# A change to a kernel

A Trainium2 kernel in raw Bass. Each change is traced through the code before it is run; then its result is given, and at the end why.

## The inputs

From the reference program:

~~~python
D_MODEL = 1024
BATCH = 1
SEQ = 512
DEPTH = 1
POOL_WINDOWS = (2, 4, 8, 16)
POOL_GROUPS = len(POOL_WINDOWS)
POOL_WIDTH = D_MODEL
POOL_GROUP = POOL_WIDTH // POOL_GROUPS
SGU_CHUNK = 128
SGU_WIDTH = D_MODEL
SGU_HEADS = 8
SGU_HEAD_DIM = SGU_WIDTH // SGU_HEADS
N_BRANCHES = 2
IN_WIDTH = POOL_WIDTH + 2 * SGU_WIDTH + N_BRANCHES * D_MODEL
D_FF = 2816
CONV_WIDTH = 3
PLE_DIM = 256
EPS = 1e-6
DEPTH_2 = 2
N_MIXERS = 2
A_HEADS = 16
A_KV_HEADS = 2
A_HEAD_DIM = 64
WINDOW = 128
BLOCK = 128
NUM_BUCKETS = 32
MAX_DISTANCE = 128
B_HEADS = 16
Q_LORA = 256
KV_LORA = 128
QK_NOPE = 64
QK_ROPE = 32
V_DIM = 64
ROPE_BASE = 10000.0
NEG = -1e30
N_A_LAYERS = (DEPTH_2 + 1) // 2
N_B_LAYERS = DEPTH_2 // 2
A_IN_COLS = (A_HEADS + 2 * A_KV_HEADS) * A_HEAD_DIM
B_IN_COLS = Q_LORA + KV_LORA + QK_ROPE
_drawn_inputs = setup_inputs
def setup_inputs(seed=0):
    out = dict(first_inputs(seed))
    for name, value in second_inputs(seed + 1).items():
        if name != "x":
            out[name + "_2"] = value
    return out
def setup_inputs(seed=0):
    import zlib
    import numpy as np
    out = dict(_drawn_inputs(seed))
    spreads = {}
    factors = {'sgu_norm': 8.0,
     'b_spatial': 3.188,
     'conv_b': 3.411,
     'ple_norm': 6.614,
     'a_q_gain_2': 6.822,
     'a_k_gain_2': 6.367,
     'a_sinks_2': 3.137,
     'b_q_norm_2': 8.0,
     'b_kv_norm_2': 5.158,
     'b_q_gain_2': 8.0,
     'b_k_gain_2': 7.998}
    for name, (base, spread) in spreads.items():
        noise = np.random.default_rng([zlib.crc32(name.encode()), seed]).standard_normal(out[name].shape)
        drawn = base * np.exp(spread * noise) if base else spread * noise
        out[name] = __import__('jax').numpy.asarray(drawn.astype(out[name].dtype))
    for name, factor in factors.items():
        out[name] = (out[name] * factor).astype(out[name].dtype)
    return out
~~~

## The kernel

This version passes the check below. Parts that the changes do not touch are left out, as marked.

~~~python
import math
from contextlib import ExitStack
import numpy as np
import concourse.bass as bass
from concourse import mybir
F32 = mybir.dt.float32
F32R = mybir.dt.float32r
BF16 = mybir.dt.bfloat16
I32 = mybir.dt.int32
ALU = mybir.AluOpType
ACT = mybir.ActivationFunctionType
AX = mybir.AxisListType
T, D, DFF = 512, 1024, 2816
EPS = 1e-6
# ... lines 15 to 26 left out
        self.events, self.vacant, self.latest, self.final = {}, {}, {}, False
    def at(self, name):
        if name in self.events:
            return self.events[name]
        assert not self.final, name
        return None, 0
# ... lines 33 to 40 left out
    def up(self, *names, free=None):
        self.n += self.step
        event = (self.sem, self.n)
        if not self.table.final:
            for name in names:
                assert name not in self.table.events, name
                self.table.events[name] = event
            for name in free if isinstance(free, list) else [free] if free else []:
                self.table.vacant.setdefault(name, []).append(event)
        self.table.latest[self.engine] = event
        return self.sem, self.step
# ... lines 52 to 54 left out
    def wait_ge(self, sem, value):
        if value and self.known.get(sem.name, 0) < value:
            self.known[sem.name] = value
            self.e.wait_ge(sem, value)
# ... lines 59 to 65 left out
        self.slots, self.home, self.before = list(slots), home, before
        self.holder, self.i = [None] * len(slots), -1
    def take(self, name):
        assert name not in self.home, name
        self.i = (self.i + 1) % len(self.slots)
        self.home[name], self.before[name] = self.slots[self.i], self.holder[self.i]
        self.holder[self.i] = name
        return name
    def part(self, k):
        other = Ring(self.slots[-k:], self.home, self.before)
        other.holder = self.holder[-k:]
        self.slots, self.holder, self.i = self.slots[:-k], self.holder[:-k], -1
        return other
# ... lines 79 to 90 left out
    def square(src, k, c0, w=256):
# ... lines 92 to 95 left out
        for h, (c0, n) in enumerate(THIRDS):
# ... lines 97 to 134 left out
        tiles.append(("bg", i, [(0, 2, 384, a["b_w_uq_2"][0][:, 384 * i:384 * i + 384]),
                                (768, 1, 512, a["b_w_ukv_2"][0][:, 512 * i:512 * i + 512])]))
# ... lines 137 to 142 left out
def order(tiles):
    steps, home, before = [], {}, {}
    banks, tmps = Ring(range(8), home, before), Ring(range(3), home, before)
# ... lines 146 to 149 left out
    def do(*step):
        steps.append(step)
# ... lines 152 to 159 left out
    def next_tile(name, i, ahead=2):
        n = now["use"]
        assert tiles[n][0:2] == (name, i), (tiles[n][0:2], name, i)
        now["use"] += 1
        while now["split"] <= min(n + ahead, NW - 1):
            split()
            load()
        return n
# ... lines 168 to 178 left out
    def dense(names, n, K, src, vi=0, base=0, kw=0, scaled=False, wide=False, ring=None):
        ready = hkeys() if src == "H" else pkeys()
# ... lines 181 to 191 left out
    def scale(names):
# ... lines 193 to 227 left out
    def norm_begin_twice(nver, R):
# ... lines 229 to 238 left out
        def third():
# ... lines 240 to 253 left out
        for h, (c0, n) in enumerate(THIRDS):
# ... lines 255 to 505 left out
def out_partial(name, src, bases, keys, ring, next_tile, norm_step, add_x, do, after=None, sums=None, late=8):
    units = [(j, c) for j in range(4) for c in range(8)]
    held = {}
    def run(n):
        for j, c in units[:n]:
            base = bases[j % len(bases)]
            if c == 0:
                held[j] = next_tile(name, j, 1)
            b = ring.take((name, j, c))
            do("dense", b, held[j], 0, 2, src, keys(), base, c)
            norm_step()
            add_x(c, b, 1.0)
            if j == 3:
                if after:
                    after(c)
                if c < late:
                    sums(c)
            if c == 7:
                do("used", held[j])
        del units[:n]
    return run
def attend_a_order(steps, banks, tmps, next_tile, norm_step, hkeys, pv, xv, h_new, h_pair, stats, add_x, do, dense):
# ... lines 528 to 547 left out
            do("used", tile[g])
# ... lines 549 to 569 left out
    def attended(c):
        q = 8 + c % 4
        pv[q] += 1
        do("pair", q, pv[q], "bank", ("a_o", c), ("a_v", 2 * c + 1), ("ao", (c - 4) // 2, 7) if c > 3 else None)
# ... lines 574 to 585 left out
    scored, turned, summed = banks.part(2), banks.part(2), banks.part(1)
    LT, LV, LO = 2, 3, 7
    out_units = out_partial("ao", "P", [8, 10], lambda: [("p", q, pv[q]) for q in range(16)], banks, next_tile,
                            norm_step, add_x, do, lambda c: h_pair(c, "ffn_norm2_2", 0), lambda c: stats(c, "s1"))
    for i in range(16 + LV):
# ... lines 591 to 609 left out
        if i >= LV:
            values(i - LV)
# ... lines 612 to 614 left out
        if i >= LV and (i - LV) % 2:
            attended((i - LV) // 2)
        if i >= LO:
            out_units(2)
        if i == 11:
            h_new("s1")
    for ring in (scored, turned, summed, products[0]):
        banks.join(ring)
    out_units(32)
def attend_b_order(banks, tmps, next_tile, norm_step, hkeys, h_new, h_pair, stats, add_x, do):
    do("b_begin")
    def latent(i, n):
        banks.take(("b_c", i))
        tmps.take(("t_bc", i))
        do("b_latent", i, n, hkeys())
        norm_step()
    n = next_tile("bkv", 0)
    latent(2, n)
    banks.take(("b_kr",))
# ... lines 634 to 657 stand in the diff
        if (u, g % 2) == (1, 1):
# ... lines 659 to 668 stand in the diff
        if c % 4 == 0:
            tile["out"] = next_tile("bo", (i, c // 4), 1)
        b = ("bo", i, c)
        banks.take(b)
        do("b_out", b, tile["out"], i, c)
        add_x(c, b, 1.0)
        if i:
            h_pair(c, "ffn_norm2_2", 8)
# ... lines 677 to 731 stand in the diff
    h_new("s3")
    for ring in (scored, turned, summed):
        banks.join(ring)
    tmps.join(third)
# ... lines 736 to 741 left out
def build(nc, a, out, ctx):
# ... lines 743 to 746 left out
    at, maybe = table.at, table.maybe
# ... lines 748 to 751 left out
    steps, home, before = order(tiles)
# ... lines 753 to 762 left out
    ident, ones = sb("ident", [128, 128]), sb("ones", [128, 128])
# ... lines 764 to 771 left out
    sm = sb("sm", [128, 320])
    ropt = sb("ropt", [128, 8, 64])
    smi = sb("smi", [128, 4], I32)
    nt = sb("nt", [128, 32])
# ... lines 776 to 778 left out
    gq_a, gk_a, gq_b, gk_b = sm[:, 5:6], sm[:, 6:7], sm[:, 7:8], sm[:, 8:9]
    lo = sm[:, 9:10]
    mhalf, most = sm[:, 11:12], sm[:, 12:13]
# ... lines 782 to 785 left out
    rs4 = sm[:, 132:136]
    kr2 = sm[:, 136:140]
    mneg, sums, small = sm[:, 160:192], sm[:, 192:224], sm[:, 224:320]
    BS = nc.dram_tensor("bias_scratch", (16, 4, 128, 256), F32, kind="Internal").ap()
    PS = nc.dram_tensor("pos_scratch", (T + 128,), I32, kind="Internal").ap()
    bank_full = signal("pe", "s_bank_full")
    w_hi, pair_hi, act_out = signal("act", "s_w_hi"), signal("act", "s_pair_hi"), signal("act", "s_act_out")
    w_lo, pair_lo, dve_out = signal("dve", "s_w_lo"), signal("dve", "s_pair_lo"), signal("dve", "s_dve_out")
    x_new = signal("dve", "s_x_new")
    w_lo_pool, pool_out = signal("pool", "s_w_lo_pool"), signal("pool", "s_pool_out")
    landed = {n: signal("dma", "d_" + n, 16) for n in (
        "x0", "x1", "par", "sm", "pos", "pos2", "rb", "ws", "p", "fill", "bw", "out", "bias0", "bias1", "raw0", "raw1")}
    def f(ap):
        return ap.bitcast(F32)
    def bank(name):
        return BANK[home[name]][:, :]
    def tmp(name):
        return TMP[:, home[name], 16:528]
# ... lines 804 to 844 left out
    SEG = [(0, 128), (128, 384), (384, 640), (640, 896)]
# ... lines 846 to 858 left out
    v_scale, v_shift, y_scale = pkf[:, 0:16], pkf[:, 16:32], pkf[:, 32:48]
    lat, lat2, rs4sq = pkf[:, 48:56], pkf[:, 56:64], pkf[:, 64:68]
    fac = [pkf[:, 112 + 16 * x:128 + 16 * x] for x in range(2)]
    ss, ny_v, ny_y = ([pkf[:, z + 16 * x:z + 16 + 16 * x] for x in range(2)] for z in (144, 208, 240))
    nmax = [pkf[:, 72 + 4 * x:76 + 4 * x] for x in range(2)]
    qts = [x.rearrange("p (n h d) -> p n h d", n=4, h=2) for x in (mflat(0, 3)[:, 0:768], mflat(0, 3)[:, 768:1536])]
    kts = [x.rearrange("p (n h d) -> p n h d", n=4, h=2) for x in (mflat(3, 6)[:, 0:768], mflat(3, 6)[:, 768:1536])]
    QK = [[(Hh[:, 4 + 2 * x + e, :], Hl[:, 4 + 2 * x + e, :]) for e in range(2)] for x in range(2)]
    PT = [[[pflat(W, 1536 + 1280 * y + z0, 1536 + 1280 * y + z1) for W in (Ph, Pl)]
# ... lines 868 to 877 left out
    sc_b = 96 ** -0.5
# ... lines 879 to 891 left out
    def pe_program(pe):
        mm, turn = pe.e.matmul, pe.e.transpose
# ... lines 894 to 897 left out
        def vacant(name):
            for event in vacated(name):
                pe.wait_ge(*event)
            return bank(name)
        def four(o, src, part=128):
            for n in range(4):
                last = turn(o[0:part, 128 * n:128 * n + 128], src(n), ident[:, :])
            return last
# ... lines 906 to 913 left out
        for kind, *s in steps:
# ... lines 915 to 945 left out
            elif kind == "dense_wide":
                names, n, vi, K, src, keys, base, c0 = s
# ... lines 948 to 1052 left out
            elif kind == "a_k_turn":
# ... lines 1054 to 1056 left out
                four(o, lambda n: kd[:, n, g, :, :].rearrange("p u d -> p (u d)")).then_inc(*bank_full.up(("a_kt", g)))
            elif kind == "a_q_turn":
# ... lines 1059 to 1061 left out
                four(o, lambda n: qt[:, n, 128 * hp:128 * hp + 128]).then_inc(*bank_full.up(("a_qt", g, hp)))
            elif kind == "a_scores":
# ... lines 1064 to 1069 left out
                for m in range(2):
# ... lines 1071 to 1075 left out
                    ins.then_inc(*bank_full.up(("a_s", h, m)))
            elif kind == "a_turns":
# ... lines 1078 to 1084 left out
                ins.then_inc(*bank_full.up(("a_t", h, m)))
            elif kind == "a_values":
# ... lines 1087 to 1098 left out
                ins.then_inc(*bank_full.up(("a_v", h)))
            elif kind == "b_latent":
# ... lines 1101 to 1104 left out
                cc = slice(0, 128) if i == 2 else slice(128 * i, 128 * i + 128)
# ... lines 1106 to 1108 left out
                ins.then_inc(*bank_full.up(("b_c", i)))
            elif kind == "b_kr":
                n, keys = s
                wh, wl = weights(n, 0)
                o = vacant(("b_kr",))
                for k in range(8):
                    pe.wait_ge(*at(keys[k]))
                    ins = mm3(o[0:32, :], wh[:, k, 128:160], wl[:, k, 128:160], Hh[:, k, :], Hl[:, k, :], k == 0, k == 7)
# ... lines 1117 to 1129 stand in the diff
                o = vacant(("b_krt",))
                pe.wait_ge(*at("b_kr_raw"))
                for n in range(4):
                    ins = turn(o[:, 32 * n:32 * n + 32], tmp(("t_kr",))[0:32, 128 * n:128 * n + 128], ident[0:32, 0:32])
                ins.then_inc(*bank_full.up(("b_krt",), free=("t_kr",)))
            elif kind == "b_unit":
# ... lines 1136 to 1140 left out
                    ins = project(o, weights(n, 0), 192 * x, 192, (2 * half, 2 * half + 1), 256, 2, (Ph, Pl),
                                  [("b_cT", 0), ("b_cT", 1)])
                else:
                    ins = project(o, weights(n, 1), 256 * x, 256, (2 * half, 2 * half + 1), 256, 1,
# ... lines 1145 to 1158 stand in the diff
                o = vacant(("b_s", h, part))
                pe.wait_ge(*at(("b_qT", h)))
                pe.wait_ge(*at(("b_kT", h)))
                for n, z in PARTS_B[part]:
                    L, qs = 128 * (n + 1), slice(128 * n, 128 * n + 128)
                    mm(o[:, z:z + L], ql[0:96, qs], kh[0:96, 0:L], start=True, stop=False)
                    mm(o[:, z:z + L], qh[0:96, qs], kl[0:96, 0:L], start=False, stop=False)
                    ins = mm(o[:, z:z + L], qh[0:96, qs], kh[0:96, 0:L], start=False, stop=True)
                ins.then_inc(*bank_full.up(("b_s", h, part)))
            elif kind == "b_turns":
                h, part = s
                E = EB[h % 3]
                o = vacant(("b_t", h, part))
                pe.wait_ge(*at(("b_scaled", h)))
                for i, (j, n) in enumerate(TURNED_B[part]):
                    ins = turn(o[:, 128 * i:128 * i + 128], E[n][:, 128 * j:128 * j + 128], ident[:, :])
                ins.then_inc(*bank_full.up(("b_t", h, part), free=[("t_e", 2), ("t_e", 3)] if (h, part) == (14, 2) else ()))
            elif kind == "b_values":
# ... lines 1177 to 1191 left out
                ins.then_inc(*bank_full.up(("b_v", h)))
            elif kind == "b_out":
# ... lines 1194 to 1202 left out
                ins.then_inc(*bank_full.up(b))
    def act_program(act):
        run = act.e.activation
        def vacant(name):
            for event in vacated(name):
                act.wait_ge(*event)
            return tmp(name)
# ... lines 1210 to 1212 left out
        for kind, *s in steps:
            if kind == "mark":
                table.alias((s[0], "act"), "act")
            elif kind == "split":
                n, _ = s
                for i, (x, y) in enumerate(halves(n)):
                    act.wait_ge(*at(("raw", n)))
                    if n > 2:
                        act.wait_ge(*at(("used", n - 3)))
# ... lines 1222 to 1289 left out
            elif kind == "v":
# ... lines 1291 to 1294 left out
                for q in range(2):
                    ins = run(vv[:, 256 * q:256 * q + 256], o[:, 256 * q:256 * q + 256], ACT.Gelu,
                              scale=rs4[:, 2 * half + q:2 * half + q + 1])
# ... lines 1298 to 1363 left out
            elif kind == "a_kv":
# ... lines 1365 to 1369 left out
                act.wait_ge(*at(("rs4", "a")))
# ... lines 1371 to 1376 left out
                ins.then_inc(*pair_hi.up(("a_v_hi", half)))
            elif kind == "a_q_out":
# ... lines 1379 to 1382 left out
                run(sq, o, ACT.Square, scale=rs4[:, b:b + 1]).then_inc(*act_out.up(("a_qsq", g, b)))
                if g:
                    act.wait_ge(*at(("a_qt", g - 1, 1)))
                run(qt[:, b, :], o, ACT.Copy, scale=rs4[:, b:b + 1]).then_inc(
                    *act_out.up(("a_q", g, b), free=("aq", g, b)))
            elif kind == "a_k_turn":
                g, = s
                act.wait_ge(*at(("a_kt", g)))
                run(Ph[:, g, :], bank(("a_kt", g)), ACT.Copy, scale=gk_a8).then_inc(*pair_hi.up(("a_kT_hi", g)))
            elif kind == "a_q_turn":
# ... lines 1393 to 1397 left out
                run(QT[c % 4][0], bank(("a_qt", g, hp)), ACT.Copy, scale=gq_a).then_inc(*pair_hi.up(("a_qT_hi", c)))
            elif kind == "a_exp":
# ... lines 1400 to 1405 left out
                run(es, nm, ACT.Exp, bias=sinkc[:, h:h + 1]).then_inc(*act_out.up(("a_exp", h)))
            elif kind == "a_pt":
# ... lines 1408 to 1412 left out
                run(Ph[:, q, 0:w], bank(("a_t", h, m))[:, 0:w], ACT.Copy).then_inc(*pair_hi.up(("a_pt_hi", h, m)))
            elif kind == "b_begin":
                all_gone(("norm", "b"))
            elif kind == "b_latent":
                i, _, _ = s
                g = gain("b_q_norm_2", i) if i < 2 else gain("b_kv_norm_2", 0)
                sq = vacant(("t_bc", i))
                act.wait_ge(*at(("b_c", i)))
                run(Ph[:, i, :], bank(("b_c", i)), ACT.Copy, scale=g).then_inc(*pair_hi.up(("b_cT_hi", i)))
                run(sq, bank(("b_c", i)), ACT.Square).then_inc(*act_out.up(("b_csq", i)))
            elif kind == "b_kr":
# ... lines 1424 to 1429 stand in the diff
                for n in range(4):
                    ins = run(kr[:, n, :], bank(("b_krt",))[:, 32 * n:32 * n + 32], ACT.Copy, scale=rs4[:, n:n + 1])
                ins.then_inc(*act_out.up("b_krn", free=("b_krt",)))
            elif kind == "b_unit":
                g, u, _ = s
                x, half = g % 2, u % 2
                tb = slice(2 * half, 2 * half + 2)
                o, t = bank(("b_u", g, u)), vacant(("t_bu", g, u))
                act.wait_ge(*at(("b_u", g, u)))
                if u < 2:
# ... lines 1440 to 1442 left out
                    if g > 1:
                        act.wait_ge(*at(("b_kt", 2 * g - 3)))
                    run(qts[x][:, tb, :, :].rearrange("p n h d -> p n (h d)"), src, ACT.Copy).then_inc(
                        *act_out.up(("b_uqk", g, u), free=("b_u", g, u)))
                else:
                    b4 = o.rearrange("p (n h d) -> p n h d", n=2, h=2)
                    run(t[:, 0:256].rearrange("p (m d) -> p m d", m=4), o.rearrange("p (m d) -> p m d", m=4)[:, :, 0:64],
                        ACT.Square).then_inc(*act_out.up(("b_usq", g, u)))
# ... lines 1451 to 1457 stand in the diff
                        n = 2 * half + q
                        dst = vB[g % 4][0][:, n, :].rearrange("p (h d) -> p h d", d=64)[:, 0:3:2, :]
# ... lines 1460 to 1473 stand in the diff
                if h > 3:
                    act.wait_ge(*at(("b_rsum", h - 4)))
                for part in (1, 2) if late else (0,):
                    act.wait_ge(*at(("b_max", h, part)))
                    for n, z in PARTS_B[part]:
                        ins = run(E[n], E[n], ACT.Exp, bias=nmax[h % 2][:, n:n + 1], scale=-1.0,
                                  accum_out=sums[:, y + n:y + n + 1])
                    ins.then_inc(*act_out.up(("b_exp", h, part)))
            elif kind == "b_pt_hi":
                h, part = s
                w = 128 * len(TURNED_B[part])
                act.wait_ge(*at(("b_t", h, part)))
                if h > 1:
                    act.wait_ge(*at(("b_v", h - 2)))
                run(PT[h % 2][part][0], bank(("b_t", h, part))[:, 0:w], ACT.Copy).then_inc(
                    *pair_hi.up(("b_pT_hi", h, part)))
            elif kind == "b_attended":
                c, = s
                act.wait_ge(*at(("b_v", 2 * c + 1)))
                run(OB[c][0], bank(("b_o", c)), ACT.Copy).then_inc(*pair_hi.up(("hb_hi", c)))
    def dve_program(dve):
        tt, ts, stt, copy, reduce = (dve.e.tensor_tensor, dve.e.tensor_scalar, dve.e.scalar_tensor_tensor,
                                     dve.e.tensor_copy, dve.e.tensor_reduce)
        rsqrts = []
        def vacant(name):
            for event in vacated(name):
                dve.wait_ge(*event)
            return tmp(name)
# ... lines 1502 to 1504 left out
        def rsqrt(dst, src, n, name, free=None):
# ... lines 1506 to 1509 left out
            ts(v, src, 1.0 / n, EPS, ALU.mult, ALU.add).then_inc(*dve_out.up((name, "mean"), free=free))
            root(dst, name)
        def root(dst, name):
            w = dst.shape[1]
            v, u = nt[:, 0:w], nt[:, 16:16 + w]
            dve.wait_ge(*at((name, "mean")))
            ts(u.bitcast(I32), v.bitcast(I32), 1, None, ALU.logical_shift_right).then_inc(*dve_out.up((name, "half")))
            dve.wait_ge(*at((name, "half")))
            ts(dst.bitcast(I32), u.bitcast(I32), -1.0, float(0x5F3759DF), ALU.mult, ALU.add).then_inc(
                *dve_out.up((name, 0)))
            for i in range(3):
                dve.wait_ge(*at((name, i)))
                tt(u, dst, dst, ALU.mult).then_inc(*dve_out.up((name, i, "y2")))
                dve.wait_ge(*at((name, i, "y2")))
                stt(u, u, -0.5, v, ALU.mult, ALU.mult).then_inc(*dve_out.up((name, i, "vy2")))
                dve.wait_ge(*at((name, i, "vy2")))
                stt(dst, u, 1.5, dst, ALU.add, ALU.mult).then_inc(*dve_out.up(name if i == 2 else (name, i + 1)))
# ... lines 1527 to 1531 left out
        def low_of(name, q, ver, src, hi, free):
            dve.wait_ge(*at(hi))
            tt(Pl[:, q, :], src, f(Ph[:, q, :]), ALU.subtract).then_inc(*pair_lo.up(("p", q, ver), free=free))
        for kind, *s in steps:
# ... lines 1536 to 1771 left out
            elif kind == "trig":
                TWO_PI = 2 * math.pi
                c1 = float(np.float32(6.28125))
# ... lines 1775 to 1854 left out
            elif kind == "a_q_norm":
# ... lines 1856 to 1861 left out
                tt(qv, qv, rq.unsqueeze(2).broadcast_to([128, 16, 64]), ALU.mult).then_inc(*dve_out.up(("a_qn", g)))
            elif kind == "a_k_turn":
                g, = s
                dve.wait_ge(*at(("a_kT_hi", g)))
                stt(Pl[:, g, :], bank(("a_kt", g)), gk_a8, f(Ph[:, g, :]), ALU.mult, ALU.subtract).then_inc(
                    *pair_lo.up(("a_kT", g), free=("a_kt", g)))
            elif kind == "a_q_turn":
# ... lines 1869 to 1872 left out
                stt(ql, bank(("a_qt", g, hp)), gq_a, f(qh), ALU.mult, ALU.subtract).then_inc(
                    *pair_lo.up(("a_qT", c), free=("a_qt", g, hp)))
            elif kind == "a_soft":
# ... lines 1876 to 1878 left out
                for m in range(2):
# ... lines 1880 to 1884 left out
                    for n in (2 * m, 2 * m + 1):
                        z0, z1 = SEG[n]
                        c0 = SEG[2 * m][0]
# ... lines 1888 to 1891 left out
                ts(nm, mx, -1.0, None, ALU.mult).then_inc(*dve_out.up(("a_nmax", h)))
            elif kind == "a_norm":
# ... lines 1894 to 1897 left out
                tt(sums_, sums_, es, ALU.add).then_inc(*dve_out.up(("a_sum", h)))
                dve.wait_ge(*at(("a_sum", h)))
                dve.e.reciprocal(sums_, sums_).then_inc(*dve_out.up(("a_rsum", h)))
            elif kind == "a_pt":
# ... lines 1902 to 1904 left out
                tt(Pl[:, q, 0:w], bank(("a_t", h, m))[:, 0:w], f(Ph[:, q, 0:w]), ALU.subtract).then_inc(
                    *pair_lo.up(("p", q, ver), free=("a_t", h, m)))
            elif kind == "b_begin":
                all_gone(("norm", "b"))
            elif kind == "b_latent":
# ... lines 1910 to 1913 left out
                stt(Pl[:, i, :], bank(("b_c", i)), g, f(Ph[:, i, :]), ALU.mult, ALU.subtract).then_inc(
                    *pair_lo.up(("b_cT", i), free=("b_c", i)))
            elif kind == "b_kr_turn":
                dve.wait_ge(*at("b_krn"))
                dve.wait_ge(*at("rotations"))
                tt(kr_t0, kr, kr, ALU.mult).then_inc(*dve_out.up("b_krsq"))
# ... lines 1920 to 1925 stand in the diff
                tt(kr_t1[:, :, 16:32], kr[:, :, 0:16], s_[:, :, 16:32], ALU.mult).then_inc(*dve_out.up("b_kr_products"))
# ... lines 1927 to 1958 stand in the diff
                at0 = 8 * (u // 2) + 4 * half
                src = tmp(("t_bu", g, u))[:, 0:384 if u < 2 else 256].rearrange("p (m d) -> p m d", m=4)
                dve.wait_ge(*at(("b_usq", g, u)))
                if g > 1:
                    dve.wait_ge(*at(("b_F", g - 2)))
                reduce(ss[g % 2][:, at0:at0 + 4], src, AX.X, ALU.add).then_inc(
                    *dve_out.up(("b_uss", g, u), free=("t_bu", g, u)))
                if u > 1:
                    b4 = bank(("b_u", g, u)).rearrange("p (n h d) -> p n h d", n=2, h=2)
                    dve.wait_ge(*at(("b_v_hi", g, u)))
                    for q in range(2):
                        n = 2 * half + q
                        hi, lo_ = (W[:, n, :].rearrange("p (h d) -> p h d", d=64)[:, 0:3:2, :] for W in vB[g % 4])
# ... lines 1972 to 1983 stand in the diff
                dve.wait_ge(*at(("b_F", h // 2)))
                dve.wait_ge(*at(("b_s", h, part)))
                if h > 1:
                    dve.wait_ge(*at(("b_exp", h - 2, 2)))
                if h > 2:
                    dve.wait_ge(*at(("b_t", h - 3, 2)))
                if h == 2:
                    for n in (3, 2):
                        for event in vacated(("t_e", n)):
                            dve.wait_ge(*event)
                for n, z in PARTS_B[part]:
                    L, i = 128 * (n + 1), 2 * n + h % 2
                    ins = dve.e.tensor_tensor_reduce(E[n], bank(("b_s", h, part))[:, z:z + L], maskb[:, 512 - L:512],
                                                     F[:, i:i + 1], most, ALU.add, ALU.min, nm[:, n:n + 1])
                ins.then_inc(*dve_out.up(("b_max", h, part), free=("b_s", h, part)))
            elif kind == "b_pt_lo":
                h, part = s
                w = 128 * len(TURNED_B[part])
                hi, lo_ = PT[h % 2][part]
                dve.wait_ge(*at(("b_pT_hi", h, part)))
                tt(lo_, bank(("b_t", h, part))[:, 0:w], f(hi), ALU.subtract).then_inc(
                    *pair_lo.up(("b_pT", h, part), free=("b_t", h, part)))
            elif kind == "b_sum":
                h, = s
                y = 4 * (h % 4)
                dve.wait_ge(*at(("b_exp", h, 2)))
                dve.e.reciprocal(sums[:, y:y + 4], sums[:, y:y + 4]).then_inc(*dve_out.up(("b_rsum", h)))
            elif kind == "b_attended":
                c, = s
                dve.wait_ge(*at(("hb_hi", c)))
                tt(OB[c][1], bank(("b_o", c)), f(OB[c][0]), ALU.subtract).then_inc(
                    *pair_lo.up(("hb", c), free=("b_o", c)))
    def pool_program(pool):
        memset, select, tt = pool.e.memset, pool.e.affine_select, pool.e.tensor_tensor
        for kind, *s in steps:
            if kind == "mark":
                table.alias((s[0], "pool"), "pool")
            elif kind == "consts":
                memset(ident[:, :], 0.0).then_inc(*pool_out.up("ident0"))
# ... lines 2023 to 2031 left out
                memset(maskb[:, :], 0.0).then_inc(*pool_out.up("maskb0"))
# ... lines 2033 to 2038 left out
                memset(TMP[:, :, 0:16], 0.0).then_inc(*pool_out.up("const"))
            elif kind == "split":
                n, low = s
                if low == "pool":
                    for i, (x, y) in enumerate(halves(n)):
                        pool.wait_ge(*at(("w_hi", n, i)))
                        pool.wait_ge(*at(("used", n - 3)))
                        tt(Wl[:, n % 3, x:y], RAW[:, n % 2, x:y], f(Wh[:, n % 3, x:y]), ALU.subtract).then_inc(
                            *w_lo_pool.up(*([("w_lo", n)] if i else [])))
            elif kind == "stats":
                nv, c, _ = s
                if c:
                    pool.wait_ge(*at(("sq_in", nv, c)))
                    pool.wait_ge(*at(("sq", nv, c - 1)))
                    tt(SQ, SQ, tmp(("t_sq", nv, c)), ALU.add).then_inc(
                        *pool_out.up(("sq", nv, c), free=("t_sq", nv, c)))
            elif kind == "stats2":
                c, _ = s
                if c:
                    pool.wait_ge(*at(("sq2_in", c)))
                    pool.wait_ge(*at(("sq2", c - 1)))
                    tt(SQ2, SQ2, tmp(("t_sq2", c)), ALU.add).then_inc(*pool_out.up(("sq2", c), free=("t_sq2", c)))
            elif kind == "v_norm":
                pool.wait_ge(*at("ws_landed"))
                select(out=wsp, in_=wsp, compare_op=ALU.is_ge, fill=0.0, base=0, pattern=[[0, 8], [-1, 128]],
                       channel_multiplier=1).then_inc(*pool_out.up("ws_masked"))
            elif kind == "bias_consts":
# ... lines 2066 to 2070 left out
                ins.then_inc(*pool_out.up("bounds"))
                memset(rb2[:, 16:32], 0.0).then_inc(*pool_out.up("rb_zero"))
            elif kind == "a_begin":
# ... lines 2074 to 2078 left out
                ins.then_inc(*pool_out.up("a_pad"))
            elif kind == "a_norm":
# ... lines 2081 to 2086 left out
                tt(v, v, rs[:, 1:4].unsqueeze(2).broadcast_to([128, 3, 256]), ALU.mult).then_inc(
                    *pool_out.up(("a_scaled", h)))
            elif kind == "b_begin":
# ... lines 2090 to 2094 left out
                ins.then_inc(*pool_out.up("b_pad"))
            elif kind == "b_rotate":
                g, = s
                q = qts[g % 2]
                t0 = pki[:, 128:384].bitcast(F32).rearrange("p (n h d) -> p n h d", n=4, h=2)
                t1, t2 = (x.rearrange("p (n h d) -> p n h d", n=4, h=2) for x in (krt[:, :], M[:, 7, 384:512]))
                c_, s_ = (table_of(0, i).unsqueeze(2).broadcast_to([128, 4, 2, 32]) for i in range(2))
                pool.wait_ge(*at("b_krot"))
                if g:
                    pool.wait_ge(*at(("b_rot", g - 1)))
# ... lines 2105 to 2107 left out
                tt(t1, q[:, :, :, 80:96], s_[:, :, :, 0:16], ALU.mult)
                tt(t2, q[:, :, :, 64:80], s_[:, :, :, 16:32], ALU.mult).then_inc(
                    *pool_out.up(("b_rot_products", g)))
                pool.wait_ge(*at(("b_rot_products", g)))
# ... lines 2112 to 2137 stand in the diff
                tt(kts[x][:, :, :, 64:96], krot.unsqueeze(2).broadcast_to([128, 4, 2, 32]),
                   rk_.unsqueeze(3).broadcast_to([128, 4, 2, 32]), ALU.mult)
                kf = kts[x].rearrange("p n h d -> p (n h) d")
                pool.wait_ge(*at(("b_uqk", g, 3)))
                tt(kf[:, :, 0:64], kf[:, :, 0:64], fk.unsqueeze(2).broadcast_to([128, 8, 64]), ALU.mult).then_inc(
                    *pool_out.up(("b_ks", g)))
            elif kind == "b_sum":
# ... lines 2145 to 2147 left out
                for n in range(4):
                    ins = tt(E[n], E[n], sums[:, y + n:y + n + 1].broadcast_to([128, 128 * (n + 1)]), ALU.mult)
                ins.then_inc(*pool_out.up(("b_scaled", h)))
    def out_m(i):
        return M[:, 2 * i:2 * i + 2, :].rearrange("p a b -> p (a b)").rearrange("p (n d) -> p n d", n=4)
    def sp_program(sp):
        dma = sp.e.dma_start
        pos = flat(a["positions_2"])
        for kind, *s in steps:
# ... lines 2157 to 2179 left out
            elif kind == "small_loads":
# ... lines 2181 to 2185 left out
                dma(smi[:, :], pos.rearrange("(n p) -> p n", p=128)).then_inc(*landed["sm"].up())
                dma(sinkc, a["a_sinks_2"].broadcast_to([128, 16])).then_inc(*landed["sm"].up())
                for name, d in (("a_q_gain_2", gq_a), ("a_k_gain_2", gk_a)):
                    gcol = flat(a[name]).rearrange("(n o) -> n o", o=1)
                    dma(d[0:64, :], gcol).then_inc(*landed["sm"].up())
                    dma(d[64:128, :], gcol).then_inc(*landed["sm"].up())
                for i, (name, d, row) in enumerate((("b_q_gain_2", gq_b, grow_q), ("b_k_gain_2", gk_b, grow_k))):
                    dma(d[0:64, :], flat(a[name]).rearrange("(n o) -> n o", o=1)[0:64, :]).then_inc(*landed["sm"].up())
                    dma(row, a[name][:, 64:96].broadcast_to([128, 32])).then_inc(
# ... lines 2195 to 2279 left out
~~~

## The check

Each version is built for the chip and then run in the instruction-level simulator with its race detector on. The run must end, and the outputs must be finite and agree with the reference within bounds. A version can fail by a data race, a semaphore race, a deadlock, NaN or inf, wrong values, a read of memory that it has not written, or a refusal by the build. The simulator fills memory that was never written with NaN and refuses most reads of bytes that still belong to an earlier tile.

## Change 1, to the kernel above

~~~diff
--- before.py
+++ after.py
@@ -634,24 +634,17 @@
     tmps.take(("t_kr",))
     do("b_kr", n, hkeys())
     do("used", n)
-    banks.take(("b_ss",))
+    banks.take(("b_ss", 1))
     do("b_sumsq", 1)
+    do("b_factors", 1)
     n = next_tile("bq", 0)
     latent(0, n)
     banks.take(("b_krt",))
     do("b_kr_turn")
-    latent(1, n)
-    do("used", n)
-    do("b_sumsq", 0)
-    do("b_factors")
-    third = tmps.part(2)
-    for n in (3, 2):
-        third.take(("t_e", n))
-    scored, turned, summed = banks.part(3), banks.part(2), banks.part(1)
     tile = {}
     def unit(g, u):
         if (u, g % 2) == (2, 0):
-            tile[g // 2] = next_tile("bg", g // 2, 1)
+            tile[g // 2] = next_tile("bg", g // 2, 1 if g else 0)
         banks.take(("b_u", g, u))
         tmps.take(("t_bu", g, u))
         do("b_unit", g, u, tile[g // 2])
@@ -659,10 +652,9 @@
             do("used", tile[g // 2])
     def rotate(g):
         do("b_rotate", g)
-    def head_qk(h):
-        for name in ("b_qt", "b_kt"):
-            banks.take((name, h))
-        do("b_qk", h)
+    def head_qk(h, e):
+        banks.take((("b_qt", "b_kt")[e], h))
+        do("b_qk", h, e)
     def attended(c):
         do("b_attended", c)
     def out_unit(i, c):
@@ -677,55 +669,76 @@
             stats(c, "s3")
         if c % 4 == 3:
             do("used", tile["out"])
-    for g in range(2):
-        for u in (2, 3, 0, 1):
-            unit(g, u)
-        rotate(g)
-        do("b_norm", g)
-        do("b_scale", g)
-    head_qk(0)
+    for u in (2, 3):
+        unit(0, u)
+    do("b_norm", 0, 8, 16)
+    do("b_scale", 0)
+    latent(1, n)
+    do("used", n)
+    for u in (2, 3):
+        unit(1, u)
+    do("b_norm", 1, 8, 16)
+    banks.take(("b_ss", 0))
+    do("b_sumsq", 0)
+    do("b_factors", 0)
+    for u in (0, 1):
+        unit(0, u)
+    rotate(0)
+    do("b_norm", 0, 0, 8)
+    head_qk(0, 1)
+    for u in (0, 1):
+        unit(1, u)
+    head_qk(0, 0)
+    do("b_scale", 1)
+    rotate(1)
+    do("b_norm", 1, 0, 8)
+    third = tmps.part(2)
+    for n in (3, 2):
+        third.take(("t_e", n))
+    scored, turned, summed = banks.part(3), banks.part(2), banks.part(1)
     LT, LV, LO = 2, 3, 11
     for i in range(16 + LV):
-        t = i - LT
+        t, v = i - LT, i - LV
         if 0 <= t < 16:
             for part in range(2):
                 turned.take(("b_t", t, part))
                 do("b_turns", t, part)
             do("b_pt_hi", t, 0)
             do("b_pt_hi", t, 1)
-        if i < 16:
-            for part in range(3):
-                scored.take(("b_s", i, part))
-                do("b_scores", i, part)
-            do("b_exp", i, 0)
-            if i < 15:
-                head_qk(i + 1)
-        if i >= LV:
-            v = i - LV
+            do("b_pt_lo", t, 0)
+        for part in range(3) if i < 16 else ():
+            scored.take(("b_s", i, part))
+            do("b_scores", i, part)
+            if part == 0:
+                do("b_exp", i, 0)
+                if 0 <= t:
+                    do("b_pt_lo", t, 1)
+        if t in (14, 15):
+            do("b_pt_lo", t, 1)
+        if i < 15:
+            for e in range(2):
+                head_qk(i + 1, e)
+        if 0 <= t < 16:
+            turned.take(("b_t", t, 2))
+            do("b_turns", t, 2)
+            do("b_pt_hi", t, 2)
+            do("b_pt_lo", t, 2)
+        if v >= 0:
             if v % 2 == 0:
                 summed.take(("b_o", v // 2))
             do("b_values", v)
         if i < 16:
             do("b_exp", i, 1)
-        if 0 <= t < 16:
-            do("b_pt_lo", t, 0)
-            do("b_pt_lo", t, 1)
-        if i < 16:
             do("b_sum", i)
         if i < 12:
             g = i // 2 + 2
             for u in (0, 1) if i % 2 else (2, 3):
                 unit(g, u)
-        if 0 <= t < 16:
-            turned.take(("b_t", t, 2))
-            do("b_turns", t, 2)
-            do("b_pt_hi", t, 2)
-            do("b_pt_lo", t, 2)
-        if i >= LV and (i - LV) % 2:
-            attended((i - LV) // 2)
+        if v >= 0 and v % 2:
+            attended(v // 2)
         if i < 12 and i % 2:
             rotate(g)
-            do("b_norm", g)
+            do("b_norm", g, 0, 16)
             do("b_scale", g)
         if i >= LO:
             out_unit(0, i - LO)
@@ -1117,13 +1130,13 @@
                 ins.then_inc(*bank_full.up(("b_kr",)))
             elif kind == "b_sumsq":
                 e, = s
-                o = vacant(("b_ss",))
+                o = vacant(("b_ss", e))
                 rows = (2,) if e else (0, 1)
                 for i in rows:
                     pe.wait_ge(*at(("b_csq", i)))
                 for n in range(4):
                     for i in rows:
-                        ins = mm(o[:, 4 * e + n:4 * e + n + 1], tmp(("t_bc", i))[:, 128 * n:128 * n + 128], ones[:, 0:1],
+                        ins = mm(o[:, n:n + 1], tmp(("t_bc", i))[:, 128 * n:128 * n + 128], ones[:, 0:1],
                                  start=i == rows[0], stop=i == rows[-1])
                 ins.then_inc(*bank_full.up(("b_sumsq", e), free=[("t_bc", i) for i in rows]))
             elif kind == "b_kr_turn":
@@ -1145,14 +1158,12 @@
                                   (Ph[:, 2:3, :], Pl[:, 2:3, :]), [("b_cT", 2)])
                 ins.then_inc(*bank_full.up(("b_u", g, u)))
             elif kind == "b_qk":
-                h, = s
+                h, e = s
                 x, hl = (h // 2) % 2, h % 2
-                pe.wait_ge(*at(("b_rot", h // 2)))
-                o = vacant(("b_qt", h))
-                four(o, lambda n: qts[x][:, n, hl, :], 96).then_inc(*bank_full.up(("b_qt", h)))
-                pe.wait_ge(*at(("b_ks", h // 2)))
-                o = vacant(("b_kt", h))
-                four(o, lambda n: kts[x][:, n, hl, :], 96).then_inc(*bank_full.up(("b_kt", h)))
+                src, ready, name = ((qts, "b_rot", "b_qt"), (kts, "b_ks", "b_kt"))[e]
+                pe.wait_ge(*at((ready, h // 2)))
+                o = vacant((name, h))
+                four(o, lambda n: src[x][:, n, hl, :], 96).then_inc(*bank_full.up((name, h)))
             elif kind == "b_scores":
                 h, part = s
                 (qh, ql), (kh, kl) = QK[h % 2]
@@ -1424,6 +1435,7 @@
                 t = vacant(("t_kr",))
                 act.wait_ge(*at(("b_kr",)))
                 run(t[0:32, :], bank(("b_kr",))[0:32, :], ACT.Copy).then_inc(*act_out.up("b_kr_raw", free=("b_kr",)))
+                run(sm[:, 13:14], mhalf, ACT.Exp)
             elif kind == "b_kr_turn":
                 act.wait_ge(*at(("b_krt",)))
                 act.wait_ge(*at(("rs4", "b")))
@@ -1451,7 +1463,7 @@
                     if g > 1:
                         act.wait_ge(*at(("b_kt", 2 * g - 3)))
                     run(kts[x][:, tb, :, 0:64], b4[:, :, :, 0:64], ACT.Copy).then_inc(*act_out.up(("b_uqk", g, u)))
-                    act.wait_ge(*at("b_lat"))
+                    act.wait_ge(*at(("b_lat", 1)))
                     if g > 3:
                         act.wait_ge(*at(("b_v", 2 * g - 7)))
                     for q in range(2):
@@ -1460,14 +1472,14 @@
                         ins = run(dst, b4[:, q, :, 64:128], ACT.Copy, scale=lat[:, 4 + n:5 + n])
                     ins.then_inc(*pair_hi.up(("b_v_hi", g, u)))
             elif kind == "b_qk":
-                h, = s
-                for e, (name, g) in enumerate((("b_qt", gq_b), ("b_kt", gk_b))):
-                    act.wait_ge(*at((name, h)))
-                    act.wait_ge(*at("small"))
-                    if h > 1:
-                        act.wait_ge(*at(("b_s", h - 2, 2)))
-                    run(QK[h % 2][e][0][0:96, :], bank((name, h))[0:96, :], ACT.Copy, scale=g[0:96, :]).then_inc(
-                        *pair_hi.up((name + "_hi", h)))
+                h, e = s
+                name, g = (("b_qt", gq_b), ("b_kt", gk_b))[e]
+                act.wait_ge(*at((name, h)))
+                act.wait_ge(*at("small"))
+                if h > 1:
+                    act.wait_ge(*at(("b_s", h - 2, 2)))
+                run(QK[h % 2][e][0][0:96, :], bank((name, h))[0:96, :], ACT.Copy, scale=g[0:96, :]).then_inc(
+                    *pair_hi.up((name + "_hi", h)))
             elif kind == "b_exp":
                 h, late = s
                 y, E = 4 * (h % 4), EB[h % 3]
@@ -1920,6 +1932,8 @@
                 dve.wait_ge(*at("b_krsq"))
                 reduce(kr2, kr_t0, AX.X, ALU.add).then_inc(*dve_out.up("b_kr2"))
                 dve.wait_ge(*at("b_kr2"))
+                ts(v_shift[:, 8:16].rearrange("p (n h) -> p n h", h=2), kr2.unsqueeze(2).broadcast_to([128, 4, 2]), 1.0 / 96,
+                   EPS, ALU.mult, ALU.add).then_inc(*dve_out.up("b_shift_k"))
                 c_, s_ = table_of(1, 0), table_of(1, 1)
                 tt(kr_t0, kr, c_, ALU.mult)
                 tt(kr_t1[:, :, 0:16], kr[:, :, 16:32], s_[:, :, 0:16], ALU.mult)
@@ -1927,32 +1941,33 @@
                 dve.wait_ge(*at("b_kr_products"))
                 tt(krot, kr_t0, kr_t1, ALU.add).then_inc(*dve_out.up("b_krot"))
             elif kind == "b_factors":
-                o = bank(("b_ss",))[:, 0:8].rearrange("p (e n) -> p e n", e=2)
+                e, = s
+                cols, both = slice(4 * e, 4 * e + 4), slice(8 * e, 8 * e + 8)
                 def twice(x):
                     return x.unsqueeze(2).broadcast_to([128, x.shape[1], 2])
                 def pairs(x):
                     return x.rearrange("p (n h) -> p n h", h=2)
-                tt(rs4sq, rs4, rs4, ALU.mult).then_inc(*dve_out.up("b_rs4sq"))
-                dve.wait_ge(*at("b_rs4sq"))
-                dve.wait_ge(*at(("b_sumsq", 1)))
-                dve.wait_ge(*at(("b_sumsq", 0)))
-                tt(lat2.rearrange("p (e n) -> p e n", e=2), o, rs4sq.unsqueeze(1).broadcast_to([128, 2, 4]),
-                   ALU.mult).then_inc(*dve_out.up("b_lat_ss", free=("b_ss",)))
-                dve.wait_ge(*at("b_lat_ss"))
-                ts(nt[:, 0:4], lat2[:, 0:4], 1.0 / 256, EPS, ALU.mult, ALU.add)
-                ts(nt[:, 4:8], lat2[:, 4:8], 1.0 / 128, EPS, ALU.mult, ALU.add).then_inc(*dve_out.up(("b_lat_r", "mean")))
-                root(lat, "b_lat_r")
-                dve.wait_ge(*at("b_lat_r"))
-                tt(lat.rearrange("p (e n) -> p e n", e=2), lat.rearrange("p (e n) -> p e n", e=2),
-                   rs4.unsqueeze(1).broadcast_to([128, 2, 4]), ALU.mult).then_inc(*dve_out.up("b_lat"))
-                dve.wait_ge(*at("b_lat"))
-                tt(lat2, lat, lat, ALU.mult).then_inc(*dve_out.up("b_lat2"))
-                dve.wait_ge(*at("b_lat2"))
-                ts(pairs(v_scale), twice(lat2), 1.0 / 96, None, ALU.mult)
-                dve.e.memset(v_shift[:, 0:8], EPS)
-                ts(pairs(v_shift[:, 8:16]), twice(kr2), 1.0 / 96, EPS, ALU.mult, ALU.add)
-                ts(pairs(y_scale[:, 0:8]), twice(lat[:, 0:4]), -sc_b, None, ALU.mult)
-                copy(pairs(y_scale[:, 8:16]), twice(lat[:, 4:8])).then_inc(*dve_out.up("b_factors"))
+                if e:
+                    dve.wait_ge(*at(("rs4", "b")))
+                    tt(rs4sq, rs4, rs4, ALU.mult).then_inc(*dve_out.up("b_rs4sq"))
+                    dve.wait_ge(*at("b_rs4sq"))
+                else:
+                    dve.e.memset(v_shift[:, 0:8], EPS)
+                dve.wait_ge(*at(("b_sumsq", e)))
+                tt(lat2[:, cols], bank(("b_ss", e))[:, 0:4], rs4sq, ALU.mult).then_inc(
+                    *dve_out.up(("b_lat_ss", e), free=("b_ss", e)))
+                dve.wait_ge(*at(("b_lat_ss", e)))
+                ts(nt[:, 0:4], lat2[:, cols], 1.0 / (128 if e else 256), EPS, ALU.mult, ALU.add).then_inc(
+                    *dve_out.up((("b_lat_r", e), "mean")))
+                root(lat[:, cols], ("b_lat_r", e))
+                dve.wait_ge(*at(("b_lat_r", e)))
+                tt(lat[:, cols], lat[:, cols], rs4, ALU.mult).then_inc(*dve_out.up(("b_lat", e)))
+                dve.wait_ge(*at(("b_lat", e)))
+                tt(lat2[:, cols], lat[:, cols], lat[:, cols], ALU.mult).then_inc(*dve_out.up(("b_lat2", e)))
+                dve.wait_ge(*at(("b_lat2", e)))
+                ts(pairs(v_scale[:, both]), twice(lat2[:, cols]), 1.0 / 96, None, ALU.mult)
+                ts(pairs(y_scale[:, both]), twice(lat[:, cols]), 1.0 if e else -sc_b, None, ALU.mult).then_inc(
+                    *dve_out.up(("b_factors", e)))
             elif kind == "b_unit":
                 g, u, _ = s
                 half = u % 2
@@ -1972,12 +1987,12 @@
                         ins = stt(lo_, b4[:, q, :, 64:128], lat[:, 4 + n:5 + n], f(hi), ALU.mult, ALU.subtract)
                     ins.then_inc(*pair_lo.up(("b_v_lo", g, u), free=("b_u", g, u)))
             elif kind == "b_qk":
-                h, = s
-                for e, (name, done, g) in enumerate((("b_qt", "b_qT", gq_b), ("b_kt", "b_kT", gk_b))):
-                    hi, lo_ = QK[h % 2][e]
-                    dve.wait_ge(*at((name + "_hi", h)))
-                    stt(lo_[0:96, :], bank((name, h))[0:96, :], g[0:96, :], f(hi[0:96, :]), ALU.mult, ALU.subtract).then_inc(
-                        *pair_lo.up((done, h), free=(name, h)))
+                h, e = s
+                name, done, g = (("b_qt", "b_qT", gq_b), ("b_kt", "b_kT", gk_b))[e]
+                hi, lo_ = QK[h % 2][e]
+                dve.wait_ge(*at((name + "_hi", h)))
+                stt(lo_[0:96, :], bank((name, h))[0:96, :], g[0:96, :], f(hi[0:96, :]), ALU.mult, ALU.subtract).then_inc(
+                    *pair_lo.up((done, h), free=(name, h)))
             elif kind == "b_scores":
                 h, part = s
                 F, nm, E = fac[(h // 2) % 2], nmax[h % 2], EB[h % 3]
@@ -2112,26 +2127,32 @@
                 tt(q[:, :, :, 64:80], t0[:, :, :, 0:16], t1, ALU.add)
                 tt(q[:, :, :, 80:96], t0[:, :, :, 16:32], t2, ALU.add).then_inc(*pool_out.up(("b_rot", g)))
             elif kind == "b_norm":
-                g, = s
-                x = g % 2
-                pool.wait_ge(*at("b_factors"))
-                pool.wait_ge(*at(("b_uss", g, 1)))
+                g, c0, c1 = s
+                v, y = ny_v[g % 2][:, c0:c1], ny_y[g % 2][:, c0:c1]
+                if c1 == 16:
+                    pool.wait_ge(*at(("b_factors", 1)))
+                    pool.wait_ge(*at("b_shift_k"))
+                    pool.wait_ge(*at(("b_uss", g, 3)))
+                if c0 == 0:
+                    pool.wait_ge(*at(("b_factors", 0)))
+                    pool.wait_ge(*at(("b_uss", g, 1)))
                 if g > 1:
                     pool.wait_ge(*at(("b_max", 2 * g - 3, 2)))
                     pool.wait_ge(*at(("b_ks", g - 2)))
-                tt(ny_v[x], ss[x], v_scale, ALU.mult).then_inc(*pool_out.up(("b_y", g, "scaled")))
-                pool.wait_ge(*at(("b_y", g, "scaled")))
-                tt(ny_v[x], ny_v[x], v_shift, ALU.add).then_inc(*pool_out.up(("b_y", g, "mean")))
-                pool.wait_ge(*at(("b_y", g, "mean")))
-                tt(ny_y[x], ny_v[x], mhalf.broadcast_to([128, 16]), ALU.pow).then_inc(*pool_out.up(("b_y", g)))
-                pool.wait_ge(*at(("b_y", g)))
-                tt(fac[x], ny_y[x], y_scale, ALU.mult).then_inc(*pool_out.up(("b_F", g)))
+                tt(v, ss[g % 2][:, c0:c1], v_scale[:, c0:c1], ALU.mult).then_inc(*pool_out.up(("b_y", g, c0, "scaled")))
+                pool.wait_ge(*at(("b_y", g, c0, "scaled")))
+                tt(v, v, v_shift[:, c0:c1], ALU.add).then_inc(*pool_out.up(("b_y", g, c0, "mean")))
+                pool.wait_ge(*at(("b_y", g, c0, "mean")))
+                tt(y, v, mhalf.broadcast_to([128, c1 - c0]), ALU.pow).then_inc(*pool_out.up(("b_y", g, c0)))
+                pool.wait_ge(*at(("b_y", g, c0)))
+                tt(fac[g % 2][:, c0:c1], y, y_scale[:, c0:c1], ALU.mult).then_inc(
+                    *pool_out.up(*([("b_Fk", g)] if c1 == 16 else []), *([("b_F", g)] if c0 == 0 else [])))
             elif kind == "b_scale":
                 g, = s
                 x = g % 2
                 rk_ = ny_y[x][:, 8:16].rearrange("p (n h) -> p n h", n=4)
                 fk = fac[x][:, 8:16]
-                pool.wait_ge(*at(("b_F", g)))
+                pool.wait_ge(*at(("b_Fk", g)))
                 pool.wait_ge(*at("b_krot"))
                 if g > 1:
                     pool.wait_ge(*at(("b_kt", 2 * g - 3)))
~~~

### Trace

1. The hunks in order.
- Ordering, before the loop: `("b_ss",)` becomes `("b_ss", 1)` and `("b_ss", 0)`. `b_factors` splits by `e`. `latent(1, n)` moves behind units (0,2) and (0,3). `tmps.part(2)` and the three `banks.part` calls move behind the first two groups. `next_tile("bg", 0, ...)` gets ahead 0.
- `head_qk` takes `e`, one bank per call.
- Loop: `b_pt_lo`, `b_turns(t, 2)` with its `b_pt_hi`, and `b_exp(i, 0)` move.
- PE `b_sumsq` writes columns 0:4 of its own bank; PE `b_qk` does one turn set.
- ACT: `run(sm[:, 13:14], mhalf, ACT.Exp)` is new; `b_lat` becomes `("b_lat", 1)`; `b_qk` by `e`.
- DVE: `b_shift_k` writes `v_shift[:, 8:16]`; `b_factors` works by halves; `b_qk` by `e`.
- Pool: `b_norm` works on column ranges and raises `b_Fk` and/or `b_F`; `b_scale` waits on `b_Fk`.

2. Bank ring before the split, from slot s: c2 s, kr s+1, ss1 s+2, c0 s+3, krt s+4, u(0,2) s+5, u(0,3) s+6, c1 s+7, u(1,2) s, u(1,3) s+1, ss0 s+2, u(0,0) s+3, u(0,1) s+4, kt0 s+5, u(1,0) s+6, u(1,1) s+7, qt0 s. This counts only printed takes. Does a take wait on something later? ss0 follows ss1, freed by `("b_lat_ss", 1)`, which needs `("rs4", "b")` and `("b_sumsq", 1)`, both queued earlier. kt0 follows u(0,2), freed by `b_v_lo`, which needs `("b_lat", 1)`, raised by `b_factors` 1. qt0 follows u(1,2), freed likewise. No cycle through banks.

3. Temporary ring: `Ring(range(3), home, before)`, each take moving one slot. Printed takes from the first latent, slot r:
- `("t_bc", 2)` r
- `("t_kr",)` r+1
- `("t_bc", 0)` r+2
- `("t_bu", 0, 2)` r
- `("t_bu", 0, 3)` r+1
- `("t_bc", 1)` r+2.
In the old order `("t_bc", 1)` was the fourth take, on slot r, whose holder t_bc 2 was freed by `b_sumsq` 1. Now it is the sixth and its `before` is `("t_bc", 0)`.

4. Who frees `("t_bc", 0)`? Only PE's `up(("b_sumsq", e), free=[("t_bc", i) for i in rows])` with e = 0, rows (0, 1). That step runs `for i in rows: pe.wait_ge(*at(("b_csq", i)))`, so it waits for `("b_csq", 1)`.
ACT raises `("b_csq", 1)` in `b_latent` with i = 1, after `sq = vacant(("t_bc", i))`. `vacant` there waits for every event in `vacated(name)`, the free events of the former holder: `("b_sumsq", 0)`.
So ACT waits for `("b_sumsq", 0)`, and PE cannot issue it before `("b_csq", 1)`. That is a closed cycle on two in-order queues. The step list agrees: `do("b_sumsq", 0)` stands after `latent(1, n)`.

5. Could another take shift the slot? `latent` calls `norm_step()` after its own take, and that body is left out. `next_tile` prints only `split()` and `load()`, with no temporary visible; the `unit` lines print one take each. If `norm_step` took one or two temporaries in `latent(0)`, the cycle would open; zero or three keep it. The visible `t_sq` tiles belong to `stats`, a separate call. `third` is not parted until later, so the ring still has three slots here. The printed lines show the cycle.

6. The remaining temporaries: u(0,2) takes the slot of t_bc 2, freed by `("b_sumsq", 1)`, already queued. u(0,3) takes t_kr's, freed by `("b_krt",)`. Both close.

7. Weights: `next_tile("bg", 0, 0)` splits only up to its own tile, which needs the tile three back used. The bq tile stays held until `do("used", n)` after `latent(1, n)`, one tile back, so it is not overwritten.

8. New ACT instruction: it reads sm column 11 and writes column 13. The writer of `mhalf` is in left-out lines (2023 to 2031), so ordering is not settled. ACT did get past many pool-dependent waits in the first layer, and `small` starts at 224. Operand types are legal: SBUF to SBUF, an fp32 column. No printed line names column 13.

9. DVE `b_factors`: e = 1 runs first. `("b_lat_r", 1)` is waited before nt is reused, so e = 0's write to `nt[:, 0:4]` follows the last read. Names carry `e`, so the uniqueness assert holds. `v_shift[:, 0:8]` is set by a DVE memset ahead of `("b_factors", 0)`. `v_shift[:, 8:16]` is covered by `b_shift_k`, which pool waits for. Scales are -sc_b and 1.0 as before; 1/256 and 1/128 match rows.

10. Pool `b_norm`: (0, 8, 16) waits `("b_uss", 0, 3)` and raises `b_Fk`; (0, 0, 8) waits `("b_uss", 0, 1)` and raises `b_F`. For g = 2, (0, 16) waits both and raises both. `fk` uses columns 8:16, covered by `b_Fk`. Scores wait on `b_F`, later in pool order than the k half. This closes.

11. Loop, i = 2: t = 0. `b_t(0,0)` and `b_t(0,1)` fill both turned banks, then `b_t(0,2)` waits for `b_pt_lo(0,0)`, queued on DVE before scores (2,0). `b_pt_lo(0,1)` sits behind DVE scores (2,0), which needs PE scores (2,0), issued earlier than turns (0,2). At i = 16 and 17, `if t in (14, 15)` supplies the missing call once each. The q and k banks alternate over the two left in `banks`, freed by DVE `b_qk`. No cycle found here.

12. Weighing: the temporary slot cycle between ACT's `vacant(("t_bc", 1))` and PE's `b_sumsq` 0 is met on every schedule, early in the second layer's b mixer, and the output cannot be reached. The hidden `norm_step` body is the only thing on the page that could shift the slot; the exp warm-up on `mhalf` is a weaker, unsettled risk. The expected result is a deadlock.

Verdict before the run: it deadlocks (chance of passing: 22 in 100).

### Result

The version deadlocked.

~~~text
DeadlockException: Deadlock detected!
simulate(): machine quiescent with 61 timeline(s) still parked — deadlock:
  core 0 I-11403: parked on SemWait { wait: SyncWait { sync_type: semaphore, id: 103, ant_name: Some("s_act_out"), wait_mode: sem_ge_imm, wait_value: Some(339), wait_reg: None }, receive_overhead_ns: 29 }
  core 0 I-16535: parked on SemWait { wait: SyncWait { sync_type: semaphore, id: 100, ant_name: Some("s_bank_full"), wait_mode: sem_ge_imm, wait_value: Some(611), wait_reg: None }, receive_overhead_ns: 8 }
[cut]
~~~

## Trying a fix

Step 4 found it. The cut message parks waits on `s_act_out` 339 and `s_bank_full` 611, likely `("b_csq", 1)` and `("b_sumsq", 0)`. `("t_bc", 1)` must avoid the slot of `("t_bc", 0)`, so, with all these temporaries on the one three-slot ring, only one unit may stand between the two latents.

~~~diff
--- before.py
+++ after.py
@@ -670,10 +670,10 @@
         if c % 4 == 3:
             do("used", tile["out"])
-    for u in (2, 3):
-        unit(0, u)
+    unit(0, 2)
+    latent(1, n)
+    do("used", n)
+    unit(0, 3)
     do("b_norm", 0, 8, 16)
     do("b_scale", 0)
-    latent(1, n)
-    do("used", n)
     for u in (2, 3):
         unit(1, u)
~~~

`("t_bc", 1)` now takes the slot of `("t_kr",)`, freed by `("b_krt",)`. Unit (0, 3) takes the slot of `("t_bc", 0)`, but ACT raises `("b_csq", 1)` before waiting there, and PE reaches `b_sumsq` 0 without that unit's square. Banks still close. The left-out `norm_step` could shift slots, and the Exp into `sm[:, 13:14]` carries an unsettled race. These risks are smaller than the evidence for the repaired cycle. Chance of passing: 77 in 100.

The patched version passed the check.

The run confirms that no deadlock or race is left in the simulator; the version was not run on a chip. Moving `latent(1, n)` ahead of unit (0, 3) cures the slot cycle. It gives up that unit's place before `latent(1)`: its ACT square now waits for `("b_sumsq", 0)`, which PE issues after units (1, 2) and (1, 3). On top of this patch, `b_sumsq` 0 could be issued directly after `latent(1, n)`, so that this wait does not stand behind those two units; without the patch that move would leave the cycle closed. Neither was tried.

## Why change 1 failed

Rule, from the code: a temporary can be retaken only after its former holder's free event, and that event must not depend on the new holder or on work that the waiting engine does behind this wait. `Ring(range(3))` moves one slot per take. In the kernel before the change, `("t_bc", 1)` was the next temporary after `("t_bc", 0)`, so it took the slot of `("t_bc", 2)`, freed by `("b_sumsq", 1)`. A chip would hang too: both waits are in the engines' in-order programs (chip not run).

The trace in hindsight. Steps 3 and 4 decided it, and the slot counts hold on recount. The message gives only semaphores and counts, not event names; what ties it to this cycle is that the patch moves only `unit(0, 3)`, `b_norm` and `b_scale` behind `latent(1, n)` and then passes.

Step 5 is false: "If `norm_step` took one or two temporaries in `latent(0)`, the cycle would open". With one, `("t_bu", 0, 3)` is the third take after `("t_bc", 0)` and gets its slot; with two, `("t_bu", 0, 2)` does. ACT's `b_unit` then waits for `("b_sumsq", 0)` before reaching `("b_csq", 1)`, so the hang stays. The patched order would hang as well with one or two such takes, so its pass rules them out.

Step 8's "No printed line names column 13" is true only of the lines other than the added `run(sm[:, 13:14], mhalf, ACT.Exp)`, which the step itself describes as writing that column.

Step 8 otherwise rested on left-out lines and a guess about first-layer waits. The patched version keeps that `Exp` and passes, which settles the doubt for the simulator only.

To carry over. When steps move between two takes from a small slot ring whose tiles one later instruction frees together, recount the takes and check that neither the second tile, nor any tile that the same engine must wait for before it fills the second, gets the first one's slot.
